# A change to a kernel

A Trainium2 kernel in Tile. Each change is traced through the code before it is run; then its result is given, and at the end why.

## The inputs

From the reference program:

~~~python
D_MODEL = 1024
BATCH = 1
SEQ = 1024
DEPTH = 1
GM_WIDTH = D_MODEL
GM_GROUPS = 8
GM_GROUP_DIM = GM_WIDTH // GM_GROUPS
GM_CHUNK = 128
SSM_D_INNER = 2 * D_MODEL
SSM_HEAD_DIM = 64
SSM_HEADS = SSM_D_INNER // SSM_HEAD_DIM
SSM_GROUPS = 8
SSM_HEADS_PER_GROUP = SSM_HEADS // SSM_GROUPS
SSM_STATE = 128
SSM_CONV = 4
SSM_CHUNK = 128
SSM_CONV_DIM = SSM_D_INNER + 2 * SSM_GROUPS * SSM_STATE
N_BRANCH = 2
SPLITS = (
    GM_WIDTH,
    2 * GM_WIDTH,
    3 * GM_WIDTH,
    3 * GM_WIDTH + SSM_D_INNER,
    3 * GM_WIDTH + SSM_D_INNER + SSM_CONV_DIM,
    3 * GM_WIDTH + SSM_D_INNER + SSM_CONV_DIM + SSM_HEADS,
    3 * GM_WIDTH + SSM_D_INNER + SSM_CONV_DIM + SSM_HEADS + D_MODEL,
)
N_IN = 3 * GM_WIDTH + SSM_D_INNER + SSM_CONV_DIM + SSM_HEADS + N_BRANCH * D_MODEL
EPS = 1e-6
kernel_name = "hybrid_gmlp_ssd_gated_merge"
_drawn_inputs = setup_inputs
def setup_inputs(seed: int = 0) -> dict:
    key = jax.random.key(seed)
    ks = jax.random.split(key, 24)
    nrm = jax.random.normal
    L, D = DEPTH, D_MODEL
    dt0 = jnp.exp(jax.random.uniform(ks[10], (L, SSM_HEADS), minval=np.log(1e-3), maxval=np.log(1e-1)))
    return {
        "x": nrm(ks[0], (BATCH, SEQ, D), jnp.float32),
        "c": nrm(ks[1], (BATCH, D), jnp.float32),
        "ada_w": nrm(ks[2], (L, D, 3 * D), jnp.float32) * D ** -0.5,
        "ada_b": 0.01 * nrm(ks[3], (L, 3 * D), jnp.float32),
        "norm_w": 1.0 + 0.1 * nrm(ks[4], (L, D), jnp.float32),
        "w_in": nrm(ks[5], (L, D, N_IN), jnp.float32) * D ** -0.5,
        "gm_ln_w": 1.0 + 0.1 * nrm(ks[6], (L, GM_WIDTH), jnp.float32),
        "gm_ln_b": 0.01 * nrm(ks[7], (L, GM_WIDTH), jnp.float32),
        "gm_ws": nrm(ks[8], (L, GM_GROUPS, GM_CHUNK, GM_CHUNK), jnp.float32) * GM_CHUNK ** -0.5,
        "gm_bs": 1.0 + 0.1 * nrm(ks[9], (L, GM_GROUPS, GM_CHUNK), jnp.float32),
        "conv_w": nrm(ks[11], (L, SSM_CONV, SSM_CONV_DIM), jnp.float32) * SSM_CONV ** -0.5,
        "conv_b": 0.01 * nrm(ks[12], (L, SSM_CONV_DIM), jnp.float32),
        "dt_bias": dt0 + jnp.log(-jnp.expm1(-dt0)),
        "a_log": jnp.log(jax.random.uniform(ks[13], (L, SSM_HEADS), minval=1.0, maxval=16.0)),
        "d_skip": 1.0 + 0.1 * nrm(ks[14], (L, SSM_HEADS), jnp.float32),
        "ssm_norm_w": 1.0 + 0.1 * nrm(ks[15], (L, SSM_D_INNER), jnp.float32),
        "w_proj_a": nrm(ks[16], (L, GM_WIDTH, D), jnp.float32) * GM_WIDTH ** -0.5,
        "w_proj_b": nrm(ks[17], (L, SSM_D_INNER, D), jnp.float32) * SSM_D_INNER ** -0.5,
        "w_out": nrm(ks[18], (L, D, D), jnp.float32) * D ** -0.5,
        "final_norm_w": 1.0 + 0.1 * nrm(ks[19], (D,), jnp.float32),
    }
def setup_inputs(seed=0):
    import zlib
    import numpy as np
    out = dict(_drawn_inputs(seed))
    spreads = {}
    factors = {'ada_b': 5.493,
     'gm_ln_w': 3.422,
     'gm_ln_b': 39.527,
     'conv_b': 24.003,
     'd_skip': 20.294,
     'gm_bs': 2.72}
    for name, (base, spread) in spreads.items():
        noise = np.random.default_rng([zlib.crc32(name.encode()), seed]).standard_normal(out[name].shape)
        drawn = base * np.exp(spread * noise) if base else spread * noise
        out[name] = __import__('jax').numpy.asarray(drawn.astype(out[name].dtype))
    for name, factor in factors.items():
        out[name] = (out[name] * factor).astype(out[name].dtype)
    return out
~~~

## The kernel

This version passes the check below. Parts that the changes do not touch are left out, as marked.

~~~python
from contextlib import ExitStack
import concourse.bass as bass
import concourse.tile as tile
from concourse import mybir
from concourse._compat import with_exitstack
from concourse.masks import make_identity
F32 = mybir.dt.float32
F32R = mybir.dt.float32r
I32 = mybir.dt.int32
AF = mybir.ActivationFunctionType
ALU = mybir.AluOpType
PSUM = bass.MemoryType.PSUM
DRAM = bass.MemoryType.DRAM
P = 128
D = 1024
S = 1024
KT = D // P
NCH = S // P
NG = 8
HPG = 4
NH = 32
HD = 64
EPS = 1e-6
COL_U, COL_V, COL_ZG = 0, 1024, 2048
COL_Z = 3072
COL_XBC = 5120
COL_DT = 9216
COL_GA, COL_GB = 9248, 10272
@with_exitstack
def hybrid_kernel(
    ctx: ExitStack,
    tc: tile.TileContext,
    x, c, ada_w, ada_b, norm_w, w_in, gm_ln_w, gm_ln_b, gm_ws, gm_bs, conv_w, conv_b,
    dt_bias, a_log, d_skip, ssm_norm_w, w_proj_a, w_proj_b, w_out, final_norm_w,
    out,
):
    nc = tc.nc
    V, A, G, PE = nc.vector, nc.scalar, nc.gpsimd, nc.tensor
    ctx.enter_context(nc.allow_non_contiguous_dma(reason="small parameter vectors"))
    x, out = x[0], out[0]
    ada_w, w_in, gm_ws, gm_bs = ada_w[0], w_in[0], gm_ws[0], gm_bs[0]
    w_proj_a, w_proj_b, w_out = w_proj_a[0], w_proj_b[0], w_out[0]
# ... lines 43 to 49 stand in the diff
    ya_d = [dt_([P, S], f"ya_d{g}") for g in range(NG)]
    mt_d = [dt_([P, S], f"mt_d{g}") for g in range(NG)]
    yb_d = [dt_([P, S], f"yb_d{n}") for n in range(2 * NG)]
    wo_d = [dt_([P, 7, 512], f"wo_d{k}") for k in range(4)]
    th_d = dt_([2 * D, S], "th_d")
    dt_d = dt_([P, 512], "dt_d")
    wb_d = [dram.tile([P, 5, 2, 512], F32, name=f"wb_d{k}", tag=f"wb_d{k}") for k in range(KT)]
    s_d = [dt_([P, 4, 6, 256], f"s_d{g}") for g in range(NG)]
    bt_d = [dt_([NCH, 4, 32, P], f"bt_d{g}") for g in range(NG)]
    const = ctx.enter_context(tc.tile_pool(name="const", bufs=1))
    def cst(shape, name, dt=F32):
        return const.tile(shape, dt, name=name, tag=name)
    edge = ctx.enter_context(tc.tile_pool(name="edge", bufs=1, side="right"))
    def edg(shape, name):
        return edge.tile(shape, F32, name=name, tag=name)
    pin = tc.keep_in_program_order
    def mm(acc, l, r, first=True, last=True):
        pin(PE.matmul(acc, l, r, start=first, stop=last))
    def tp(dst, src, idn):
        pin(PE.transpose(dst, src, idn))
    def f32(t):
        return t.bitcast(F32)
    def load(dst, src):
        pin(nc.sync.dma_start(dst, src))
    def store(dst, src):
        nc.scalar.dma_start(dst, src)
    ident = cst([P, P], "ident")
    make_identity(nc, ident)
    ones = cst([P, P], "ones")
    G.memset(ones, 1.0)
    tri = cst([P, P], "tri")
    G.affine_select(out=tri, in_=ones, compare_op=ALU.is_ge, fill=0.0, base=0,
                    pattern=[[1, P]], channel_multiplier=-1)
    nhalf = cst([P, NCH], "nhalf")
    V.memset(nhalf, -0.5)
    def rsqrt(dst, v, tmp):
        V.tensor_scalar(dst.bitcast(I32), v.bitcast(I32), -0.5, float(0x5F3759DF),
                        op0=ALU.mult, op1=ALU.add)
        for _ in range(3):
            V.tensor_mul(tmp, dst, dst)
            V.scalar_tensor_tensor(tmp, tmp, -0.5, v, op0=ALU.mult, op1=ALU.mult)
            V.scalar_tensor_tensor(dst, tmp, 1.5, dst, op0=ALU.add, op1=ALU.mult)
# ... lines 92 to 94 left out
    dtb = cst([P, NH], "dtb")
    abc = cst([P, NH], "abc")
    dskt = edg([P, 16], "dskt")
    dsk = cst([P, NH], "dsk")
    sc = edg([P, KT], "sc")
    dthq = cst([P, NCH * NH], "dthq")
    dde = cst([P, NCH * NH], "dde")
    nacs = cst([P, NCH * NH], "nacs")
    cd = cst([P, NCH * NH], "cd")
    ssq = cst([P, NG * NCH + 24], "ssq")
# ... lines 105 to 109 left out
    hpool = tc.tile_pool(name="hpool", bufs=1, reuse_waits="tile")
# ... lines 111 to 113 left out
    for nm in BN:
# ... lines 115 to 118 left out
    ps0 = tc.tile_pool(name="ps0", bufs=1, space=PSUM)
    psum0 = ps0.__enter__()
    def ax(name, tag="pm"):
        return psum0.tile([P, 512], F32, name=name, tag=tag, bufs=2 if tag == "px" else 1)
# ... lines 123 to 130 left out
    w4pool = tc.tile_pool(name="w4pool", bufs=1, side="right", reuse_waits="tile")
    w4p = w4pool.__enter__()
    w4 = [w4p, 6]
    def wide(name, dt=F32):
        return w4[0].tile([P, S], dt, name=name, tag="w4", bufs=w4[1])
    with tc.tile_pool(name="p0", bufs=1, reuse_waits="tile") as p0:
# ... lines 137 to 144 left out
        def aw_tile(n):
            return p0.tile([P, KT, 2, P], F32, name=f"aw{n}", tag="aw", bufs=2)
# ... lines 147 to 157 left out
        def load_pk():
            at = 0
            for src, n in [(c, 8), (norm_w, 8), (ada_b, 24)]:
                load(pk[at : at + n, :], src[0].rearrange("(r q) -> r q", q=P))
                at += n
        def load_aw(n):
# ... lines 164 to 166 left out
            for j in range(2):
                load(aw[n][:, :, j, :],
                     ada_w[:, j * D + k * P : j * D + (k + 1) * P].rearrange("(k p) c -> p k c", p=P))
        def load_w0(n):
            k = KS[n]
            raw = p0.tile([P, W0], F32, name=f"w0r{n}", tag="w0r", bufs=2)
            hi = p0.tile([P, W0], F32R, name=f"w0h{n}", tag="w0h", bufs=2)
            lo = p0.tile([P, W0], F32R, name=f"w0l{n}", tag="w0l", bufs=2)
            load(raw, w_in[k * P : (k + 1) * P, COL_GA : COL_GA + W0])
# ... lines 176 to 180 left out
        def load_x(ts):
            for t in ts:
                load(xt[t], x[t * P : (t + 1) * P, :])
# ... lines 184 to 190 left out
        wd = p0.tile([P, KT, NH], F32, name="wd", tag="wd")
        def late_loads():
            load(wd, w_in[:, COL_DT : COL_DT + NH].rearrange("(k p) c -> p k c", p=P))
        def warm(n):
            for _ in range(n):
                mm(pd[:, 0:P], ident, ones)
# ... lines 197 to 201 left out
        pin(V.scalar_tensor_tensor(sc, sc, 1.0, par[:, 0:8], op0=ALU.add, op1=ALU.mult))
        pin(V.tensor_scalar_mul(sc, sc, 0.5))
        pin(V.tensor_copy(scz[:, :, 0:1], sc.unsqueeze(2)))
        def matvec(n):
            pms[n] = pm = ax(f"pm{n}")
            for i in range(KT):
                q = i % 4
                mm(pm[32 * q : 32 * q + 32, 0:256], scz[:, i, :], aw[n][:, i].rearrange("p j c -> p (j c)"),
                   i < 4, i >= 4)
            row = p0.tile([P, 256], F32, name=f"row{n}", tag="row", bufs=2)
            pin(A.copy(row, pm[:, 0:256]))
            mds[n] = row
        def modulation_product(n):
            pm, row = pms[n], mds[n]
            for j in range(2):
                mm(pm[:, 256 + j : 257 + j], row[:, j * P : (j + 1) * P], ones[:, 0:1])
        def modulation(n):
            k, pm = KS[n], pms[n]
            md = p0.tile([P, 2], F32, name=f"md{n}", tag="md", bufs=3)
            pin(V.tensor_add(md[:, 0:1], pm[:, 256:257], par[:, 16 + k : 17 + k]))
            pin(V.scalar_tensor_tensor(md[:, 1:2], pm[:, 257:258], par[:, 24 + k : 25 + k], par[:, 8 + k : 9 + k],
                                       op0=ALU.add, op1=ALU.mult))
# ... lines 224 to 230 left out
        def rows_of_h(n, h):
            k, md, px = KS[n], mds[n], pxs[n, h]
            if k < 4 and h:
                b12 = wide(f"b12_{k}", F32R)
                hh, hl = b12[:, 0:512], b12[:, 512:1024]
            else:
                nm = ("b11" if k < 4 else ("b21", "b22")[h])
                hh, hl = bop[nm][0][k % 4], bop[nm][1][k % 4]
# ... lines 239 to 241 left out
            if n + h:
                for t in (hh, hf):
                    pin(A.activation(t, px, AF.Identity, scale=md[:, 1:2], bias=md[:, 0:1]))
            else:
                pin(V.tensor_scalar(hf, px, md[:, 1:2], md[:, 0:1], op0=ALU.mult, op1=ALU.add))
                pin(V.tensor_copy(hh, hf))
            pin(V.tensor_sub(hl, hf, f32(hh)))
            hhs[n, h] = (hh, hl)
# ... lines 250 to 259 left out
        def first_products(n):
            raw, wh, wl = wk[n]
            for h in halves(n):
                hh, hl = hhs[n, h]
                for lw, r in ((wh, hh), (wl, hh), (wh, hl)):
                    for i, c0 in enumerate((0, P)):
                        mm(accs[i][h], lw[:, c0 : c0 + P], r, n == 0 and lw is wh and r is hh,
                           n == KT - 1 and r is hl)
                        yield
        def dt_products(k):
            for q, (kk, h) in enumerate(((k, 0), (k + 4, 0), (k, 1), (k + 4, 1))):
                mm(pd[32 * q : 32 * q + 32, :], wd[:, kk, :], hfs[kk, h], k == 0, k == 3)
# ... lines 272 to 278 left out
        def factors(a, b):
            bs = slice(a, b)
            pin(V.tensor_scalar(sq0[:, bs], sq0[:, bs], 1.0 / D, EPS, op0=ALU.mult, op1=ALU.add))
            pin(G.tensor_tensor(rs[:, bs], sq0[:, bs], nhalf[:, bs], op=ALU.pow))
# ... lines 283 to 293 left out
        def square_v(t):
            pin(V.scalar_tensor_tensor(junk2, xt[t], 1.0, xt[t], op0=ALU.mult, op1=ALU.mult,
# ... lines 296 to 398 left out
    wpool = tc.tile_pool(name="wpool", bufs=1, reuse_waits="tile")
    wp = wpool.__enter__()
    wspool = tc.tile_pool(name="wspool", bufs=1, reuse_waits="tile")
    wsp = wspool.__enter__()
    gmpool = tc.tile_pool(name="gmpool", bufs=1, side="right", reuse_waits="tile")
    gm = gmpool.__enter__()
    gxpool = tc.tile_pool(name="gxpool", bufs=1, side="right", reuse_waits="tile")
    gx = gxpool.__enter__()
    def first_gate(i):
# ... lines 408 to 410 left out
        later(2 + i, store, th_d[i * P : (i + 1) * P, :], sg)
    def small_parameters():
        load(dtb, dt_bias.to_broadcast([P, NH]))
        load(abc, a_log.to_broadcast([P, NH]))
        load(dsk, d_skip.to_broadcast([P, NH]))
        pkb = wide("pkb").rearrange("p (i q) -> p i q", q=P)
        G.memset(pkb[:, 0], 0.0)
        at = 0
        for src, n in [(conv_b, 32), (ssm_norm_w, 16), (gm_ln_w, 8), (gm_ln_b, 8)]:
            load(pkb[at : at + n, 0], src[0].rearrange("(r q) -> r q", q=P))
            at += n
        load(pkb[:, 1], conv_w[0].rearrange("k (i q) -> (k i) q", q=P))
        later(4, small_parameters2, pkb)
    def small_parameters2(pkb):
# ... lines 425 to 429 left out
        for hh in range(2):
            part = slice(hh * HD, (hh + 1) * HD)
            V.tensor_copy(dskt[part, :], dsk.rearrange("p (i h) -> p i h", h=2)[part, :, hh])
    def first_dt():
        dtt = wide("dtt")[:, 0:512]
        pin(V.tensor_copy(dtt, pd))
        later(2, store, dt_d, dtt)
    def bank(name):
        if pairs_done:
            pairs_done.append(name)
            if len(pairs_done) % 4 == 2:
                return psum.tile([P, 512], F32, name=name, tag="px", bufs=2)
        return psum.tile([P, 512], F32, name=name, tag="bk", bufs=6)
# ... lines 443 to 452 left out
    def wt(name, tag, bufs, dt=F32R):
        return (wsp if tag == "ws" else wp).tile([P, 512], dt, name=name, tag=tag, bufs=bufs)
    def pair_weights(name, c1, c2):
        a = {}
        for nm, col, k0 in (("11", c1, 0), ("21", c2, 0), ("22", c2, 4), ("12", c1, 4)):
            a[nm] = t = wt(f"a{nm}{name}", "ws", 8, F32)
            load(t.rearrange("p (k c) -> p k c", k=4),
# ... lines 460 to 485 left out
    def pair(name, ops, done1, done2, after=None, whole=False):
        keep = pin if name in first_c1 and not p2r else lambda i: i
        after = after or (lambda n: None)
# ... lines 489 to 495 left out
        px = psum.tile([P, 512], F32, name=f"x{name}", tag="px", bufs=2)
# ... lines 497 to 500 left out
        py = bank(f"y{name}")
        product(py, ops["p5"], "t1")
        c2 = wide(f"c2{name}") if p2r else None
        p5 = c2[:, 512:1024] if p2r else gm.tile([P, 512], F32, name=f"p5{name}", tag="p5")
# ... lines 505 to 520 left out
        if p2r:
# ... lines 522 to 543 left out
    def dt_part1():
        dtt = wide("dtt2")
        load(dtt[:, 0:512], dt_d)
# ... lines 547 to 549 left out
    def dt_part1a(dtt, sm1, sm2):
        v3 = lambda t: t.rearrange("p (a b) -> p a b", a=NCH)
        bc = lambda t: t.unsqueeze(1).to_broadcast([P, NCH, NH])
        n = NCH * NH
        e, q, pl, dtr = (sm1[:, i] for i in range(4))
        dth, adt = sm2[:, 0], sm2[:, 1]
        pt = bank("pdtt")
# ... lines 557 to 559 left out
        pt4 = pt[:, 0:n].rearrange("p (h a c) -> p h a c", h=2, a=4)
        for a in range(4):
            mm(pt4[:, :, a, :], dtt[:, a * P : (a + 1) * P], dtt[:, 512:576])
        V.tensor_tensor(v3(dtr), v3(pt[:, 0:n]), bc(dtb), op=ALU.add)
        V.scalar_tensor_tensor(e, dtr, -1.0, dtr, op0=ALU.mult, op1=ALU.max)
        A.activation(e, e, AF.Exp, scale=-1.0)
        later(2, dt_part1b, e, q, pl, dtr, dth, adt)
    def dt_part1b(e, q, pl, dtr, dth, adt):
        V.tensor_scalar_add(q, e, 2.0)
        V.reciprocal(q, q)
        V.tensor_mul(e, e, q)
        V.tensor_mul(q, e, e)
        V.tensor_scalar_mul(pl, q, 1.0 / 19)
        later(2, dt_part1c, e, q, pl, dtr, dth, adt, (17, 15, 13, 11))
    def dt_part1c(e, q, pl, dtr, dth, adt, ms):
        for m in ms:
            V.scalar_tensor_tensor(pl, pl, 1.0 / m, q, op0=ALU.add, op1=ALU.mult)
        if ms[-1] == 11:
            later(2, dt_part1c, e, q, pl, dtr, dth, adt, (9, 7, 5, 3))
        else:
            later(2, dt_part1d, e, pl, dtr, dth, adt)
    def dt_part1d(e, pl, dtr, dth, adt):
        v3 = lambda t: t.rearrange("p (a b) -> p a b", a=NCH)
        bc = lambda t: t.unsqueeze(1).to_broadcast([P, NCH, NH])
        V.scalar_tensor_tensor(pl, pl, 1.0, e, op0=ALU.add, op1=ALU.mult)
        V.tensor_scalar(dtr, dtr, 0.0, 0.5, op0=ALU.max, op1=ALU.mult)
        V.tensor_add(dth, dtr, pl)
        pin(A.activation(abc, abc, AF.Exp))
        pin(V.tensor_scalar_mul(abc, abc, -2.0))
        V.tensor_mul(v3(adt), v3(dth), bc(abc))
        V.tensor_scalar_mul(dthq, dth, 2.0)
        later(8, dt_part2, dth, adt)
    def dt_part2(dth, adt):
        n = NCH * NH
        pa = bank("pacs")
        mm(pa[:, 0:n], tri, adt)
        mm(pa[:, n : 2 * n], ones, adt)
        V.tensor_scalar_mul(nacs, pa[:, 0:n], -1.0)
        A.activation(cd, pa[:, n : 2 * n], AF.Exp)
        V.tensor_add(dde, pa[:, n : 2 * n], nacs)
        A.activation(dde, dde, AF.Exp)
        V.tensor_mul(dde, dde, dthq)
        later(3, dt_part3)
    def dt_part3():
        act = wide("act")[0:NH, :]
        for q in range(2):
            pt = bank(f"pact{q}")
# ... lines 607 to 616 stand in the diff
        load(wsn, gm_ws.rearrange("g t s -> t g s"))
        G.affine_select(out=wsn, in_=wsn, compare_op=ALU.is_ge, fill=0.0, base=0,
                        pattern=[[0, NG], [-1, P]], channel_multiplier=1)
        later(4, mix_weights2, wsn)
    def mix_weights2(wsn):
        nonlocal wst
        wst = gx.tile([P, NG, P], F32, name="wst", tag="wst")
        for q in range(2):
            pw = bank(f"pw{q}")
            for i in range(4):
                tp(pw[:, i * P : (i + 1) * P], wsn[:, q * 4 + i, :], ident)
            V.tensor_copy(wst[:, q * 4 : q * 4 + 4, :], pw.rearrange("p (a b) -> p a b", a=4))
        later(3, mix_weights3)
    def parts_of(src, name):
        hi, lo, one = wide(f"{name}h", F32R), wide(f"{name}l", F32R), wide(f"{name}1", F32R)[:, 0:P]
        V.tensor_copy(one, ones)
        A.copy(hi, src)
        V.tensor_sub(lo, src, f32(hi))
        return one, hi, lo
    def mix_weights3():
        later(2, mix_weights4, *parts_of(wst.rearrange("p a b -> p (a b)"), "ws"))
    def mix_weights4(one, hi, lo):
        for q in range(2):
            pr = bank(f"prs{q}")
            for n, t in enumerate((hi, lo)):
                mm(pr, one, t[:, q * 512 : (q + 1) * 512], n == 0, n == 1)
            for i in range(4):
                g = q * 4 + i
                gs = slice(g * P, (g + 1) * P)
                V.scalar_tensor_tensor(bsb[:, gs], pr[:, i * P : (i + 1) * P], lnb[:, g : g + 1], bsb[:, gs],
                                       op0=ALU.mult, op1=ALU.add)
    gacc = [None]
    def gate_part(ks):
        if gacc[0] is None:
            gacc[0] = wide("gacc")
        for k in ks:
            w = wide(f"ag{k}")
            load(w, ada_w[k * P : (k + 1) * P, 2048:3072])
            if k == 0:
                V.tensor_scalar_mul(gacc[0], w, sc[:, k : k + 1])
            else:
                V.scalar_tensor_tensor(gacc[0], w, sc[:, k : k + 1], gacc[0], op0=ALU.mult, op1=ALU.add)
        if ks[-1] == KT - 1:
            gb = gm.tile([P, D], F32, name="gb", tag="bsb")
            load(gb, ada_b[:, 2048:3072].to_broadcast([P, D]))
# ... lines 662 to 664 left out
    def gate_part3(gb, one, hi, lo):
        for n in range(2):
            pg = bank(f"pg{n}")
            ns = slice(n * 512, (n + 1) * 512)
            for m, t in enumerate((hi, lo)):
                mm(pg, one, t[:, ns], m == 0, m == 1)
# ... lines 671 to 675 left out
    def gated_weights(gb, i):
# ... lines 677 to 680 left out
        for b, (r, c) in enumerate(((0, 1), (0, 0), (1, 0), (1, 1))):
            load(r4[:, b], w_out[(j + 4 * r) * P : (j + 4 * r + 1) * P, cols[c]])
# ... lines 683 to 696 left out
    def gated_store(i, t, a, b):
        j, q = divmod(i, 2)
        store(wo_d[j][:, a:b, q * 256 : (q + 1) * 256], t)
# ... lines 700 to 702 left out
    def wb_load(i):
        k, j = halves_b[i]
        wbr[i] = raw = pre.tile([P, 4, 2 * P], F32, name=f"wbr{i}", tag="wbr")
        for k0, t in ((k, raw[:, 0:4:3]), (k + KT, raw[:, 1:3])):
            load(t, w_proj_b[k0 * P : (k0 + 1) * P, :].rearrange("p (b j c) -> p j b c", b=2, j=2)[:, j])
# ... lines 708 to 711 left out
    def wb_low(i, hl, at, n, t):
        k, j = halves_b[i]
        V.tensor_sub(hl[:, :, 1], t, f32(hl[:, :, 0]))
        store(wb_d[k][:, at : at + n, :, j * 2 * P : (j + 1) * 2 * P], f32(hl))
# ... lines 716 to 727 left out
    def v_block():
# ... lines 729 to 733 left out
        def quadrant(nm, k):
            r, c = {"11": (0, 0), "21": (0, 1), "22": (4, 1), "12": (4, 0)}[nm]
            w = wt(f"av{nm}_{k}", "ws", 8, F32)
            load(w, w_in[(r + k) * P : (r + k + 1) * P, COL_V + c * 512 : COL_V + (c + 1) * 512])
# ... lines 738 to 778 left out
        ps = {"x": [psum.tile([P, 512], F32, name=f"vx{j}", tag="px", bufs=2) for j in range(2)]}
# ... lines 780 to 785 left out
        def finished(nm, i):
# ... lines 787 to 789 left out
            for j in range(2):
                V.bn_stats(bst[:, rows + j, c, :], w[:, j * 512 : (j + 1) * 512])
                store(v_d[4 * c : 4 * c + 4].rearrange("g p q -> p g q")[:, :, (rows + j) * P : (rows + j + 1) * P],
# ... lines 793 to 808 left out
        for u, (nm, k) in enumerate(units):
# ... lines 810 to 838 left out
    def v_stats():
# ... lines 840 to 843 left out
        V.scalar_tensor_tensor(vr[:, 2, :], mv[:, :, 0], -1.0, vr[:, 1, :], op0=ALU.mult, op1=ALU.mult)
    vns = {}
    def mix_load(g):
        vns[g] = vn = wide(f"vm{g}")
        load(vn, v_d[g])
# ... lines 849 to 851 left out
    def mix(g):
# ... lines 853 to 855 left out
        for q in range(2):
            pm = bank(f"mix{g}_{q}")
            for i in range(4):
                ch = 4 * q + i
                mm(pm[:, i * P : (i + 1) * P], vn[:, ch * P : (ch + 1) * P], wst[:, g, :])
            V.scalar_tensor_tensor(
                ya[:, q * 512 : (q + 1) * 512].rearrange("p (a b) -> p a b", a=4),
                pm.rearrange("p (a b) -> p a b", a=4), lnw[:, g : g + 1],
                bsb[:, gs].unsqueeze(1).to_broadcast([P, 4, P]), op0=ALU.mult, op1=ALU.add)
# ... lines 865 to 870 left out
    def u_done(g):
        def done(cu):
            A.activation(cu, cu, AF.Gelu_apprx_tanh)
            V.tensor_mul(cu, cu, vns[g])
            store(ya_d[g], cu)
        return done
    def conv_done(i, g, r):
        def done(cc):
            ac = wide(f"ac{i}")
            A.activation(ac, cc, AF.Identity, scale=conv_wt[:, 3, i : i + 1], bias=conv_bt[:, i : i + 1])
            for s in (1, 2, 3):
                V.scalar_tensor_tensor(ac[:, s:], cc[:, : S - s], conv_wt[:, 3 - s, i : i + 1], ac[:, s:],
                                       op0=ALU.mult, op1=ALU.add)
            A.activation(ac, ac, AF.Silu)
            store(s_d[g][:, :, r, :], ac.rearrange("p (s t) -> p s t", s=4))
# ... lines 886 to 888 left out
    def turned(g, cc, ac):
        V.transpose(cc, ac)
        for n in range(4):
            ns = slice(32 * n, 32 * n + 32)
            store(bt_d[g].rearrange("c b t n -> t (c b) n")[:, :, ns], cc[ns].rearrange("p (b n) -> p b n", n=32))
    def z_done(g, j):
        def done(cz):
            A.activation(cz, cz, AF.Silu)
            store(s_d[g][:, :, 4 + j, :], cz.rearrange("p (s t) -> p s t", s=4))
        return done
    def gate_done(i):
        def done(cg):
            A.activation(cg, cg, AF.Tanh, scale=0.5)
            store(th_d[i * P : (i + 1) * P, :], cg)
# ... lines 903 to 907 left out
    for g in range(NG):
# ... lines 909 to 911 left out
                      conv_done(2 * g, g, 2), conv_done(2 * g + 1, g, 3), None))
    light = []
    for g in range(NG):
        light.append((f"z{g}", COL_Z + 2 * g * P, COL_Z + (2 * g + 1) * P, z_done(g, 0), z_done(g, 1), None))
    gpairs = []
    for i in range(2, 16, 2):
        gpairs.append((f"g{i}", gcol(i), gcol(i + 1), gate_done(i), gate_done(i + 1), None))
    for g in range(NG):
        jobs.append(convs.pop(0))
        jobs.append((f"uz{g}", COL_ZG + g * P, COL_U + g * P, zg_done(g), u_done(g), g))
    light = [p for q in zip(light, gpairs[:5] + [None] * 3) for p in q if p]
    while convs:
        jobs.append(convs.pop(0))
        for _ in range(1 if len(convs) in (1, 4, 7) else 2):
            jobs.append(light.pop(0))
    tail = gpairs[5:]
    def fac(t, g, s):
        return t.rearrange("p (c h) -> p c h", h=NH)[:, 2 * s : 2 * s + 2, HPG * g : HPG * (g + 1)]
    NSET = 5
    nstep = [0]
    work, last, posts = [], {}, []
    def link(key, f):
        if key in last:
            with tc.issue_after(last[key]):
                i = f()
        else:
            i = f()
        last[key] = i.ins
        return i
    def beside_step():
        for w in work:
            if w[0] <= slot[0]:
                work.remove(w)
                w[1](*w[2:])
                return
    class Group:
        def __init__(self, g):
            self.g, self.pre, self.st, self.yz, self.y, self.bn = g, {}, None, {}, {}, {}
        def fetch(self, s):
            g, nm = self.g, f"{self.g}_{s}"
# ... lines 952 to 966 stand in the diff
            load(bn, bt_d[self.g][2 * s : 2 * s + 2].rearrange("c b t n -> (b t) c n"))
            self.bn[s] = bn.rearrange("p c n -> p (c n)")
        def mask(self, s):
# ... lines 970 to 985 stand in the diff
            sl, dcy, ea = self.pre[s]
# ... lines 987 to 999 stand in the diff
                                    fac(f, g, s).unsqueeze(3).to_broadcast([P, 2, HPG, HD]), op=ALU.mult))
                xs.append(t)
            self.pre[s] = (sl, dcy, self.bn.pop(s), xs[0], xs[1], ea)
        def front(self, s):
            g, nm = self.g, f"{self.g}_{s}"
            sl, dcy, bn, xd, xe, ea = self.pre[s]
            yi = bank(f"yi{nm}")
# ... lines 1007 to 1014 stand in the diff
            sp = bank(f"sp{nm}")
            two = s < NCH // 2 - 1
            self.sts = [self.st]
            for i in range(2 if two else 1):
                mm(sp[:, i * 256 : (i + 1) * 256], bn[:, i * P : (i + 1) * P], xe[:, i * 256 : (i + 1) * 256])
            self.add_state(s, 0, sp)
            if two:
                self.mul_state(s, 1)
            y1 = turn(y1_r, f"y1{nm}", F32).rearrange("p (j t) -> p j t", j=2)
            for j in range(2):
                link("V", lambda: V.scalar_tensor_tensor(y1[:, j], sl[:, 2 + j], dskt[:, 2 * g + j : 2 * g + j + 1],
                                           yi[:, j * 256 : (j + 1) * 256], op0=ALU.mult, op1=ALU.add))
            self.y[s] = y1
            if two:
                self.add_state(s, 1, sp)
        def mul_state(self, s, i):
            n = order.index((self.g, s))
            self.next = (st1[n % 2], st2[n % 3])[i]
            if self.st is not None:
                v3 = lambda t: t.rearrange("p (h w) -> p h w", h=HPG)
                link("G", lambda: G.tensor_mul(v3(self.next), v3(self.st),
                                 fac(cd, self.g, s)[:, i].unsqueeze(2).to_broadcast([P, HPG, HD])))
        def add_state(self, s, i, sp):
            if self.st is None:
                self.mul_state(s, i)
                link("V", lambda: V.tensor_copy(self.next, sp[:, 0:256]))
            else:
                link("V", lambda: V.tensor_add(self.next, self.next, sp[:, i * 256 : (i + 1) * 256]))
            self.st = self.next
            self.sts.append(self.st)
        def back(self, s):
            sl = self.pre[s][0]
            yn = bank(f"yn{self.g}_{s}")
            for i in range(2):
                if self.sts[i] is not None:
                    for j in range(2):
                        mm(yn[:, j * 256 + i * P : j * 256 + (i + 1) * P], self.sts[i][:, j * P : (j + 1) * P],
                           sl[:, 0, i * P : (i + 1) * P])
            self.evacuate(s, self.y.pop(s), yn)
            if s % 2:
                self.post(s // 2)
        def evacuate(self, s, y1, yn):
            g, nm = self.g, f"{self.g}_{s}"
            sl, ea = self.pre[s][0], self.pre[s][5]
# ... lines 1059 to 1068 stand in the diff
            g = self.g
            for j in range(2):
                store(yb_d[2 * g + j][:, q * 512 : (q + 1) * 512], self.yz[q][:, j])
            yz = self.yz[q]
            if g < NG - 2 or q == 0:
                later(8, self.squares, q, [yz[:, j] for j in range(2)])
            else:
                later(3, self.late_squares)
        def late_squares(self):
            self.late = [turn(r, f"lq{self.g}{j}", F32) for j, r in enumerate((ym_r, y1_r))]
            for j in range(2):
                link("A", lambda: A.activation(self.late[j], self.yz[1][:, j], AF.Square))
            later(1, self.late_sum)
        def late_sum(self):
            link("G", lambda: G.tensor_add(self.late[0], self.late[0], self.late[1]))
        def squares(self, q, sq):
            for j in range(2):
                link("A", lambda: A.activation(sq[j], sq[j], AF.Square))
            work.append((slot[0] + 3, self.sum, q, sq))
        def sum(self, q, sq):
            link("G", lambda: G.tensor_add(sq[0], sq[0], sq[1]))
            later(2, posts.append, (self, q, sq[:1]))
        def post2(self, q, sq):
            g = self.g
            late = g >= NG - 2 and q
            pq, row = rows_bank[0](f"pq{g}_{q}"), (cwt, tri)[g % 2]
            for i in range(4):
                mm(pq[32 * i : 32 * i + 32, 0:P], ones[:, 0:32], sq[0][:, i * P : (i + 1) * P])
            keep = pin if late else lambda i: i
            with tc.high_priority():
                keep(V.tensor_scalar(row, pq[:, 0:P], 1.0 / 256, EPS, op0=ALU.mult, op1=ALU.add))
            keep((nc.gpsimd if late else nc.scalar).dma_start(ms_d[g][:, q * 512 : (q + 1) * 512].rearrange("o (i p) -> (o i) p", p=P),
                                     row[0:P:32, :]))
            if q == 1 and not late:
                later(3, self.post3)
        def columns(self):
            return ssq[:, self.g * NCH : (self.g + 1) * NCH]
        def post3(self):
            load(self.columns(), ms_d[self.g].rearrange("o (p c) -> (o p) c", p=P))
            if self.g < NG - 2:
                work.append((slot[0] + 3, self.root))
        def root(self):
            f = lambda: G.tensor_tensor(self.columns(), self.columns(), nhalf, op=ALU.pow)
            if self.g < NG - 2:
                link("G", f)
                later(3, self.post4)
            else:
                f()
        def post4(self):
            store(rs_d[self.g].rearrange("o (p c) -> (o p) c", p=P), self.columns())
    groups = [Group(g) for g in range(NG)]
    rows_bank = [bank]
    order = [(2 * r + j, s) for r in range(NG // 2) for s in range(4) for j in range(2)]
    done_f, done_m, done_d, done_t = [0], [0], [0], [0]
    def fetch(n):
        while done_f[0] < min(n, len(order)):
            g, s = order[done_f[0]]
            groups[g].fetch(s)
            done_f[0] += 1
    def turned_b(n):
        while done_t[0] < min(n, len(order)):
            g, s = order[done_t[0]]
            groups[g].turned(s)
            done_t[0] += 1
    def masks(n):
        while done_m[0] < min(n, len(order)):
            g, s = order[done_m[0]]
            groups[g].mask(s)
            done_m[0] += 1
    def decays(n):
        while done_d[0] < min(n, len(order)):
            g, s = order[done_d[0]]
            groups[g].decay(s)
            done_d[0] += 1
    def start_ssd():
        fetch(2)
        turned_b(3)
        for n in range(2):
            later(3 + 5 * n, masks, n + 1)
            later(4 + 5 * n, decays, n + 1)
            g, s = order[n]
            later(13 + n, groups[g].prep, s)
    def stats():
        v_stats()
        mix_load(0)
    later(216, dt_part1)
    later(25, small_parameters)
    later(30, mix_weights)
    for k in range(KT):
        later(68 + 10 * k, gate_part, [k])
    yas, was, war, ya_raw, ya_tags = [], {}, {}, {}, {}
    room = [f"{nm}{v}{k}" for nm in BN for v in "hl" for k in range(4)]
    def take(name, tag=None, dt=F32R):
# ... lines 1162 to 1164 left out
    def turn(r, name, dt=F32R):
        tags, at = r
        at[0] += 1
        return take(name, tags[(at[0] - 1) % len(tags)], dt)
    def ya_load(k):
        ya_tags[k] = tags = [room.pop(0) for _ in range(4)]
        yh, yl = ([take(f"y{v}{k}{i}", tags[2 * n + i]) for i in range(2)] for n, v in enumerate("hl"))
        for i in range(2):
            load(f32(yl[i]), ya_d[k][:, i * 512 : (i + 1) * 512])
# ... lines 1174 to 1181 left out
    def wa_load(dd):
        war[dd] = []
        for i in range(2):
            wr = turn(war_r[0], f"wa{dd}_{i}", F32)
            load(wr.rearrange("p (k c) -> p k c", k=4),
                 w_proj_a[i * 512 : (i + 1) * 512, dd * P : (dd + 1) * P].rearrange("(k p) c -> p k c", p=P))
            war[dd].append(wr)
    def wa_block(dd):
        was[dd] = []
        for i, wr in enumerate(war.pop(dd)):
            wh, wl = turn(wah_r[0], f"wah{dd}_{i}"), turn(wal_r[0], f"wal{dd}_{i}")
# ... lines 1193 to 1222 left out
    p2r = ps1 = psum = None
    def open_banks():
        nonlocal ps1, psum
        ps0.__exit__(None, None, None)
        ps1 = tc.tile_pool(name="ps1", bufs=1, space=PSUM, reuse_waits="tile")
# ... lines 1228 to 1230 left out
    for n, (name, _, _, d1, d2, g) in enumerate(todo):
        if n == 0:
            later(5, stats)
        if n == NPRE:
            gxpool.__exit__(None, None, None)
            prepool = tc.tile_pool(name="prepool", bufs=1, side="right", reuse_waits="tile")
# ... lines 1237 to 1242 left out
        if n == len(jobs):
# ... lines 1244 to 1248 left out
            p2rpool = tc.tile_pool(name="p2r", bufs=1, side="right", reuse_waits="tile")
            p2r = p2rpool.__enter__()
            w4[:] = [p2r, 4]
# ... lines 1252 to 1254 left out
        if n + 2 == len(todo):
            wspool.__exit__(None, None, None)
            p2xpool = tc.tile_pool(name="p2x", bufs=1, side="right", reuse_waits="tile")
            p2x = p2xpool.__enter__()
            start_ssd()
        if g is not None:
            later(1 if g else 3, mix, g)
            if g + 1 < NG:
# ... lines 1263 to 1269 left out
    p2qpool = tc.tile_pool(name="p2q", bufs=1, side="right", reuse_waits="tile")
    p2q = p2qpool.__enter__()
    def proj_a():
        for dd in range(KT):
# ... lines 1274 to 1276 left out
            for h in range(2):
                th = turn(tha_r, f"tha{dd}_{h}", F32)
                load(th, th_d[dd * P : (dd + 1) * P, h * 512 : (h + 1) * 512])
                ths.append(th)
                pms.append(bank(f"pma{dd}_{h}"))
            for k in range(KT):
# ... lines 1283 to 1285 left out
                for n, (lw, r) in enumerate(((wh, yh), (wh, yl), (wl, yh))):
                    for h in range(2):
                        mm(pms[h], lw[:, ks], r[h], k + n == 0, k == KT - 1 and n == 2)
# ... lines 1289 to 1294 left out
            for h in range(2):
                keep(V.scalar_tensor_tensor(ths[h], ths[h], 1.0, pms[h], op0=ALU.add, op1=ALU.mult))
# ... lines 1297 to 1300 left out
    tha_r, ea_r, y1_r, ym_r = (ring(c) for c in (4, 3, 2, 2))
# ... lines 1302 to 1362 left out
    room.extend(ea_r[0] + [st_tag])
# ... lines 1364 to 1367 left out
    def big(name, dt=F32):
        pool, tag, b = ((p2r, "dcy", 2), (p2q, "dcy", 3), (p2q, "dcy", 3), (p2q, "dcy", 3), (p2r, "w4", 4),
                        (p2r, "w4", 4), (p2r, "dcy", 2), (p2r, "w4", 4), (p2r, "w4", 4))[big_r[0] % 9]
        big_r[0] += 1
        return pool.tile([P, S], dt, name=name, tag=tag, bufs=b)
# ... lines 1373 to 1381 left out
    def gate_slot(name):
        n_gate[0] += 1
        pool, tag, b = ((p2r, "ea", 2), (p2x, "xe", 3), (p2x, "xd", 3), (p2x, "xe", 3), (p2x, "xd", 3), (p2x, "xe", 3),
                        (p2x, "xd", 3), (p2r, "ea", 2))[n_gate[0] % 8]
        return pool.tile([P, 512], F32, name=name, tag=tag, bufs=b)
# ... lines 1387 to 1391 left out
    def y_load(n, h):
        hs = slice(h * 512, (h + 1) * 512)
        if n % 2 == 0:
            rbs[n // 2, h] = rb = turn(rb_r, f"rb{n}_{h}", F32)
            load(rb, rs_d[n // 2][:, hs].to_broadcast([P, 512]))
        yt[n, h] = t = slot_tile(f"yn{n}_{h}")
        load(t, yb_d[n][:, hs])
    def y_norm(n, h):
        t = yt[n, h]
        f = lambda: V.scalar_tensor_tensor(t, t, snw[:, n : n + 1], rbs[n // 2, h], op0=ALU.mult, op1=ALU.mult)
        if n < 4 and h == 0:
            link("V", f)
# ... lines 1404 to 1408 left out
    def loads(u):
        nm, k = units[u]
        if nm in fresh:
# ... lines 1412 to 1414 left out
        if nm in WB:
            load(f32(t), wb_d[k][:, WB[nm]])
        else:
            raws[u] = raw = gate_slot(f"{nm}r{k}") if nm == "p1" else slot_tile(f"{nm}r{k}")
            n = k if nm == "p1" else KT + k
            load(raw, w_proj_b[n * P : (n + 1) * P, 0:512])
    def operands(u):
        nm, k = units[u]
        if nm in fresh:
# ... lines 1424 to 1434 left out
        hi, lo = turn(bh_r, f"{nm}bh{k}"), turn(bl_r, f"{nm}bl{k}")
# ... lines 1436 to 1441 left out
        if nm not in WB:
# ... lines 1443 to 1445 left out
        if nm == "p5":
            give(f"yn{k}_1")
        elif nm == "p7":
            give(f"yn{k}_0")
        elif nm == "p2":
            give(f"p2r{k}")
            V.tensor_sub(b21, b21, b22)
            give(f"yn{KT + k}_1")
        elif nm == "p4":
            give(f"yn{KT + k}_0")
    def multiply(u, ps):
        nm, k = units[u]
# ... lines 1458 to 1465 left out
    def gate_load(b, h):
        hs = slice(h * 512, (h + 1) * 512)
        th, ma = gate_slot(f"tg{b}_{h}"), gate_slot(f"ma{b}_{h}")
        load(th, th_d[(KT + b) * P : (KT + b + 1) * P, hs])
        load(ma, mt_d[b][:, hs])
        gates[b, h] = th, ma
    places, m_sl = [], [(p2r, 2), (p2q, 3), (p2q, 3), (p2q, 3), (p2r, 2)]
    def place(name):
        if not places and m_sl:
            pool, b = m_sl.pop(0)
            t = pool.tile([P, 3, 512], F32R, name=f"m{name}", tag="sl", bufs=b)
# ... lines 1477 to 1486 left out
    def split(nm, j, last=True):
# ... lines 1488 to 1495 left out
    def merged(b, h, c, name):
# ... lines 1497 to 1499 left out
        V.scalar_tensor_tensor(dst, th, 1.0, acc, op0=ALU.add, op1=ALU.mult)
        V.tensor_add(dst, dst, ma)
        nm = (("a11", "a21"), ("a12", "a22"))[b // 4][h]
# ... lines 1503 to 1519 left out
    def wo_load(nm, j):
        wor[nm, j] = t = slot_tile(f"wl{nm}{j}", F32R)
        load(f32(t), wo_d[j][:, WO[nm]])
# ... lines 1523 to 1528 left out
    def row_load(t):
        rows[t] = big(f"r{t}")
        load(rows[t], x[t * P : (t + 1) * P, :])
# ... lines 1532 to 1551 left out
    ps3 = tc.tile_pool(name="ps3", bufs=1, space=PSUM, reuse_waits="tile")
# ... lines 1553 to 1558 left out
    for u, (nm, k) in enumerate(units):
# ... lines 1560 to 1568 left out
        if nm == "p1" and k == 2:
            for tags, _ in (y1_r, ym_r):
                room.extend(tags)
        if nm == "p1" and k in (1, 4):
            for late in groups[NG - 2 :]:
                late.post4() if k == 4 else late.post3()
            if k == 1:
                for late in groups[NG - 2 :]:
# ... lines 1577 to 1585 left out
        if nm in ("p7", "p2", "p4") and k % 2 == (nm != "p4"):
# ... lines 1587 to 1609 left out
    def inv_root(n, w):
        t, y, v = (dde[:, 8 * i + n : 8 * i + n + w] for i in range(3))
        V.tensor_add(t, part[:, n : n + w], part[:, 8 + n : 8 + n + w])
        V.tensor_scalar(t, t, 1.0 / D, EPS, op0=ALU.mult, op1=ALU.add)
        V.tensor_scalar(y.bitcast(I32), t.bitcast(I32), -0.5, float(0x5F3759DF), op0=ALU.mult, op1=ALU.add)
        V.tensor_scalar_mul(v, t, -0.5)
        for _ in range(3):
            V.tensor_mul(t, y, y)
            V.tensor_mul(t, t, v)
            V.scalar_tensor_tensor(y, t, 1.5, y, op0=ALU.add, op1=ALU.mult)
        return y
    def out_products(ps, nm, bn, j, t, cs, first):
        tsl = slice(t * P, (t + 1) * P)
        (ah, al), (bh, bl) = opa[nm, j], [p[0] for p in opb[bn, j]]
        for n, (a, b) in enumerate(((ah, bh), (ah, bl), (al, bh))):
            pin(PE.matmul(ps, a[:, tsl], b[:, cs], start=first and n + j == 0, stop=n == 2 and j == 3,
# ... lines 1626 to 1629 left out
    def collect(t, c, ps, done):
# ... lines 1631 to 1634 left out
        if done:
            A.activation(junk, r[:, cs], AF.Square, accum_out=part[:, 8 * c + t : 8 * c + t + 1])
            if c and t < 4:
                G.tensor_mul(r[:, cs], r[:, cs], fnw[:, cs])
    def finish(t, y):
        r = rows[t]
        if t < 4:
            pin(A.mul(r[:, 512:1024], r[:, 512:1024], y))
            pin(V.scalar_tensor_tensor(r[:, 0:512], r[:, 0:512], y, fnw[:, 0:512], op0=ALU.mult, op1=ALU.mult))
        else:
            V.scalar_tensor_tensor(r, r, y, fnw, op0=ALU.mult, op1=ALU.mult)
        nc.sync.dma_start(out[t * P : (t + 1) * P, :], r)
    def root(t):
        v, y = (dde[:, 8 * i + t : 8 * i + t + 1] for i in range(2))
        pin(V.tensor_add(v, part[:, t : t + 1], part[:, 8 + t : 9 + t]))
        pin(V.tensor_scalar(v, v, 1.0 / D, EPS, op0=ALU.mult, op1=ALU.add))
        pin(G.tensor_tensor(y, v, nhalf[:, 0:1], op=ALU.pow))
# ... lines 1652 to 1661 left out
    for nm, bn, pn, first, t0, c, done in PRODUCTS:
# ... lines 1663 to 1676 left out
        if nm == "a11":
# ... lines 1678 to 1682 left out
            for t in range(4):
                collect(t0 + t, c, ps[t], done)
            fnw = big("fnw")
            load(fnw, final_norm_w.unsqueeze(0).to_broadcast([P, D]))
# ... lines 1687 to 1689 left out
        for t in range(4):
# ... lines 1691 to 1694 left out
            collect(t0 + t, c, ps[t], done)
# ... lines 1696 to 1725 left out
    pin(G.tensor_mul(r[:, lo], r[:, lo], fnw[:, lo]))
# ... lines 1727 to 1730 left out
    pin(V.tensor_scalar(v, part[:, 3:4], dde[:, 33:34], 1.0 / D, op0=ALU.add, op1=ALU.mult))
    pin(G.tensor_tensor(y, v, nhalf[:, 0:1], op=ALU.pow))
    pin(A.mul(r[:, 512:1024], r[:, 512:1024], y))
    nc.scalar.dma_start(out[3 * P : 4 * P, 512:1024], r[:, 512:1024])
    pin(V.scalar_tensor_tensor(r[:, hi], r[:, hi], y, fnw[:, hi], op0=ALU.mult, op1=ALU.mult))
# ... lines 1736 to 1765 left out
~~~

## The check

Each version is built for the chip and then run in the instruction-level simulator with its race detector on. The run must end, and the outputs must be finite and agree with the reference within bounds. A version can fail by a data race, a semaphore race, a deadlock, NaN or inf, wrong values, a read of memory that it has not written, or a refusal by the build. The simulator fills memory that was never written with NaN and refuses most reads of bytes that still belong to an earlier tile. Tile gives a tile its slot at its first write; tiles of one tag take their slots in the order in which the code first writes them, while other ready work may be reordered; a deadlock over slots is found when the kernel is built.

## Change 1, to the kernel above

~~~diff
--- before.py
+++ after.py
@@ -43,7 +43,7 @@
     dram = ctx.enter_context(tc.tile_pool(name="dram", bufs=1, space=DRAM))
     def dt_(shape, name):
         return dram.tile(shape, F32, name=name, tag=name)
-    acs_d = dt_([NG, 4, HPG, 256], "acs_d")
+    acs_d = dt_([NG, 4, 2, HPG, P], "acs_d")
     rs_d = [dt_([1, S], f"rs_d{g}") for g in range(NG)]
     ms_d = [dt_([1, S], f"ms_d{g}") for g in range(NG)]
     v_d = dt_([NG, P, NCH * P], "v_d")
@@ -607,10 +607,12 @@
             for i in range(4):
                 ch = q * 4 + i
                 tp(pt[0:NH, i * P : (i + 1) * P], nacs[:, ch * NH : (ch + 1) * NH], ident)
-            V.tensor_scalar_mul(act[:, q * 512 : (q + 1) * 512], pt[0:NH, :], -1.0)
+            for s in range(2 * q, 2 * q + 2):
+                V.tensor_scalar_mul(act[:, s * 256 : (s + 1) * 256].rearrange("p (u i l) -> p u i l", u=2, i=2),
+                                    pt[0:NH, s % 2 * 256 : (s % 2 + 1) * 256].rearrange("p (i u l) -> p u i l", u=2, i=2), -1.0)
         for g in range(NG):
-            store(acs_d[g].rearrange("s h t -> h s t"),
-                  act[HPG * g : HPG * (g + 1), :].rearrange("h (s t) -> h s t", s=4))
+            store(acs_d[g].rearrange("s u h t -> h (s u) t"),
+                  act[HPG * g : HPG * (g + 1), :].rearrange("h (s t) -> h s t", s=8))
     def mix_weights():
         load(bsb, gm_bs.rearrange("g t -> (g t)").unsqueeze(0).to_broadcast([P, D]))
         wsn = wide("wsn").rearrange("p (g s) -> p g s", g=NG)
@@ -952,15 +954,18 @@
             n = nstep[0] % NSET
             nstep[0] += 1
             pool, b = (p2r, 2) if n < 2 else (p2q, NSET - 2)
-            dcy = pool.tile([P, HPG, 2, P], F32, name=f"dcy{nm}", tag="dcy", bufs=b)
-            load(dcy.rearrange("p h i l -> p (h i l)"),
-                 acs_d[g, s].rearrange("h t -> (h t)").unsqueeze(0).to_broadcast([P, HPG * 256]))
+            dcy = pool.tile([P, 2, HPG, 2, HD], F32, name=f"dcy{nm}", tag="dcy", bufs=b)
+            load(dcy[0:HD].rearrange("p u h i l -> p (u h i l)"),
+                 acs_d[g, s].rearrange("u h t -> (u h t)").unsqueeze(0).to_broadcast([HD, HPG * 256]))
+            load(dcy[HD:P, 1].rearrange("p h i l -> p (h i l)"),
+                 acs_d[g, s, 1].rearrange("h t -> (h t)").unsqueeze(0).to_broadcast([HD, HPG * P]))
             sl = pool.tile([P, 6, 256], F32, name=f"sl{nm}", tag="sl", bufs=b)
             load(sl, s_d[g][:, s])
             if n < 2:
-                ea = p2r.tile([P, 2, 256], F32, name=f"ea{nm}", tag="ea", bufs=2)
+                ea = p2r.tile([P, 512], F32, name=f"ea{nm}", tag="ea", bufs=2)
             else:
-                ea = turn(ea_r, f"ea{nm}", F32).rearrange("p (j t) -> p j t", j=2)
+                ea = turn(ea_r, f"ea{nm}", F32)
+            ea = ea.rearrange("p (u j t) -> p u j t", u=2, j=2)
             self.pre[s] = (sl, dcy, ea)
         def turned(self, s):
             bn = p2x.tile([P, 2, P], F32, name=f"bn{self.g}_{s}", tag="bn", bufs=3)
@@ -970,16 +975,16 @@
             sl, dcy, ea = self.pre[s]
             for hh in range(2):
                 link("A", lambda: A.activation(ea[hh * HD : (hh + 1) * HD],
-                                               dcy.rearrange("p (j e) i l -> p e j (i l)", e=2)[hh * HD : (hh + 1) * HD, hh],
+                                               dcy.rearrange("p u (j e) i l -> p e u j (i l)", e=2)[0:HD, hh],
                                                AF.Exp))
-            d8 = dcy.rearrange("p h i l -> p (h i) l")
+            d8 = dcy.rearrange("p u h i l -> p u (h i) l")
             link("G", lambda: G.affine_select(out=d8, in_=d8, compare_op=ALU.is_ge, fill=-1e30, base=0,
-                                pattern=[[0, 2 * HPG], [1, P]], channel_multiplier=-1))
+                                pattern=[[HD, 2], [0, 2 * HPG], [1, HD]], channel_multiplier=-1))
         def decay(self, s):
             dcy, sub = self.pre[s][1], fac(nacs, self.g, s)
             for i in range(2):
                 for h in range(HPG):
-                    link("A", lambda: A.activation(dcy[:, h, i, :], dcy[:, h, i, :], AF.Exp,
+                    link("A", lambda: A.activation(dcy[:, :, h, i, :], dcy[:, :, h, i, :], AF.Exp,
                                                    bias=sub[:, i, h : h + 1]))
         def prep(self, s):
             g, nm = self.g, f"{self.g}_{s}"
@@ -987,13 +992,15 @@
             px, pc = bank(f"px{nm}"), bank(f"pc{nm}")
             for i in range(2):
                 tsl = slice(i * P, (i + 1) * P)
-                mm(pc[:, i * P : (i + 1) * P], sl[:, 1, tsl], sl[:, 0, tsl])
+                mm(pc[:, 0:256].rearrange("p (u i l) -> p i u l", u=2, i=2)[:, i], sl[:, 1, tsl],
+                   sl[:, 0, tsl].rearrange("p (u l) -> p u l", u=2))
                 tp(px[:, i * 256 : i * 256 + P], sl[:, 2, tsl], ident)
                 tp(px[:, i * 256 + P : i * 256 + 256], sl[:, 3, tsl], ident)
             x4 = px.rearrange("p (i h w) -> p i h w", i=2, h=HPG)
             xs = []
-            d3 = dcy.rearrange("p h i l -> p h (i l)")
-            link("V", lambda: V.tensor_tensor(d3, d3, pc[:, 0:256].unsqueeze(1).to_broadcast([P, HPG, 256]), op=ALU.mult))
+            d3 = dcy.rearrange("p u h i l -> p u h (i l)")
+            link("V", lambda: V.tensor_tensor(d3, d3, pc[:, 0:256].rearrange("p (u t) -> p u t", u=2).unsqueeze(2).to_broadcast(
+                [P, 2, HPG, P]), op=ALU.mult))
             for v, f in (("xd", dthq), ("xe", dde)):
                 t = p2x.tile([P, 512], F32, name=f"{v}{nm}", tag=v, bufs=3)
                 link("V", lambda: V.tensor_tensor(t.rearrange("p (i h w) -> p i h w", i=2, h=HPG), x4,
@@ -1007,8 +1014,8 @@
             for i in range(2):
                 for h in range(HPG):
                     j, hh = h // 2, h % 2
-                    mm(yi[hh * HD : (hh + 1) * HD, j * 256 + i * P : j * 256 + (i + 1) * P],
-                       xd[:, i * 256 + h * HD : i * 256 + (h + 1) * HD], dcy[:, h, i, :])
+                    mm(yi[hh * HD : (hh + 1) * HD, j * 256 + i * P : j * 256 + (i + 1) * P].rearrange("p (u l) -> p u l", u=2),
+                       xd[:, i * 256 + h * HD : i * 256 + (h + 1) * HD], dcy[:, :, h, i, :])
             while posts:
                 p, q, sq = posts.pop(0)
                 p.post2(q, sq)
@@ -1059,10 +1066,12 @@
             if s % 2 == 0:
                 self.yz[s // 2] = p2r.tile([P, 2, 512], F32, name=f"yz{nm}", tag="w4", bufs=4)
             yz = self.yz[s // 2][:, :, (s % 2) * 256 : (s % 2 + 1) * 256]
-            m = turn(ym_r, f"ym{nm}", F32).rearrange("p (j t) -> p j t", j=2)
+            m = turn(ym_r, f"ym{nm}", F32)
             t0 = 0 if s else P
-            link("V", lambda: V.tensor_tensor(m[:, :, t0:], yn.rearrange("p (j l) -> p j l", j=2)[:, :, t0:], ea[:, :, t0:],
-                                op=ALU.mult))
+            cuts = lambda t: t.rearrange("p (n u l) -> p u n l", u=2, l=HD)[:, :, (0 if s else 1) : 4 : (1 if s else 2)]
+            eau = ea.rearrange("p u j (i l) -> p u (j i) l", i=2)[:, :, (0 if s else 1) : 4 : (1 if s else 2)]
+            link("V", lambda: V.tensor_tensor(cuts(m), cuts(yn), eau, op=ALU.mult))
+            m = m.rearrange("p (j t) -> p j t", j=2)
             link("G", lambda: G.tensor_add(y1[:, :, t0:], y1[:, :, t0:], m[:, :, t0:]))
             link("G", lambda: G.tensor_mul(yz, y1, sl[:, 4:6]))
         def post(self, q):
~~~

### Trace

1. Hunks in order.
- `acs_d`: DRAM shape becomes [NG, 4, 2, HPG, P], same size.
- `dt_part3`: `act` is written in (u i l) order per 256 columns, from PSUM `pt`; the store to `acs_d` is re-cut.
- `fetch`: `dcy` (tag "dcy") becomes [P, 2, HPG, 2, HD], filled by two loads; `ea` is viewed as (u j t).
- `mask`: Exp into `ea` now reads `dcy[0:HD]`; the `affine_select` pattern gains a u term.
- `decay`: Exp on `dcy[:, :, h, i, :]`.
- `prep`: matmul output in bank `pc` is strided; the `d3` multiply is 4-D.
- `front`: `yi` output and the `dcy` moving operand are (u l).
- `evacuate`: the product `m = yn * ea` goes through `cuts` and `eau`.

2. `act` and `acs_d`. `pt` column c holds chunk 4q + c//128, position c%128. For q=0, s=0 reads `pt[:, 0:256]` and s=1 reads 256:512; for q=1, s=2 reads 0:256 (chunks 4, 5) and s=3 reads 256:512 (chunks 6, 7). Input "(i u l)" has chunk i, half u. The output lands at s*256 + u*128 + i*64 + l. All 1024 columns of `act` are written. The store views `act` as 8 pieces of 128 with index (s u); in `acs_d[g]` s steps 1024 and u steps 512, so (s u) merges with step 512. Then `acs_d[g, s, u, h, i*64+l]` is the cumulative sum of head 4g+h, chunk 2s+i, time u*64+l. The layout is consistent.

3. Size of `dcy`: 2*4*2*64 = 1024 fp32, 4096 bytes per partition, as the old 4*2*128. `ea` stays 512 fp32. No pool grows.

4. Who writes `dcy` before its first read? The old load, `to_broadcast([P, HPG * 256])`, filled all 128 partitions and 1024 columns. The new loads are:
- `load(dcy[0:HD]..., ...to_broadcast([HD, HPG * 256]))`: partitions 0 to 63, columns 0 to 1023.
- `load(dcy[HD:P, 1]..., ...to_broadcast([HD, HPG * P]))`: partitions 64 to 127, columns 512 to 1023.
Partitions 64 to 127, columns 0 to 511 (u=0, bytes 0 to 2047) get no load. `fetch` has no memset. That block is source position 64 to 127 against time 0 to 63, entirely above the causal diagonal.

5. Does anything read that block before it is written? The first user in `mask` is the Exp into `ea`, whose input is `[0:HD, hh]`: partitions 0 to 63 only, fully loaded. The second is
`G.affine_select(out=d8, in_=d8, ..., fill=-1e30, ...)` with `d8 = dcy.rearrange("p u h i l -> p u (h i) l")`, unsliced: 128 partitions by 2 by 8 by 64. Its `in_` operand names the unloaded block. The predicate is 64u + l - p >= 0. At u=0, p=64, l=63 it gives -1; at p=127, l=0 it gives -127. Every element of the block takes the fill, so the loaded value would not matter to the result. The input pattern still covers those bytes, and this instruction is the first to touch them under the tile's name.

6. What do those bytes hold on each trip? `start_ssd` calls `fetch(2)`: order[0] = (0,0) with n=0 and order[1] = (1,0) with n=1, both in `p2r`, tag "dcy", bufs 2. `p2r` is opened with `side="right"` at `n == len(jobs)`, after `gxpool.__exit__`, also a right-side pool; the exact addresses depend on lines left out. So on the first two trips the block is either an earlier pool's bytes or never written. Trips n=2, 3, 4 take the three `p2q` slots. The sixth fetch, order[5] = (1,2), has n = 5 % 5 = 0 and is the third tile of the two-slot `p2r` tag, so it reuses the slot of `dcy0_0`. That tile had all 1024 columns written by `affine_select`, `decay` and the `d3` multiply. The new tile `dcy1_2` rewrites three quarters by DMA. The fourth quarter still belongs to `dcy0_0` when `mask` reads `d8`. The last fetch, index 31, has n=1 and the same pattern. The check refuses most reads of bytes that belong to an earlier tile; that condition is met at the sixth step at the latest, on every schedule.

7. Could NaN show instead? If the first slots were never-written memory, they hold NaN, but the select discards them for -1e30. `decay` then computes exp(-1e30 + bias) = 0. No NaN leaves the select; the fault stays the read itself.

8. `ea`. `"p u (j e) i l -> p e u j (i l)"` with head h = 2j+e gives [64, 2, 2, 128] for `hh`; the output `ea[hh*HD:(hh+1)*HD]` is [64, u, j, 128]. For hh=1 ScalarE reads partitions 0 to 63 and writes 64 to 127. Both are quadrant starts; the Trainium skill does not say whether an activation may shift partitions. Every partition of the broadcast holds equal values, so head 2j+hh reaches the rows where `yi` and `yn` keep it. Both halves of `ea` are written in full.

9. `prep`. For i=0 the output covers `pc` columns 0:64 and 128:192; for i=1, 64:128 and 192:256. All within one bank, 128 columns per matmul, each with `first=True, last=True`. The Trainium skill, page "PSUM — Partial Sum Buffer", states that the first flag clears written-bits and leaves data. Nothing accumulates, so the i=0 columns survive. `pc[:, 0:256]` is then (u i l), matching `d3` as (u, h, (i l)) with h broadcast. The multiply takes one PSUM input. Values agree with the old layout.

10. `front`. The moving operand `dcy[:, :, h, i, :]` steps u by 512 within a partition, streams t = u*64+l, and the output view (u l) is contiguous 128 columns. `yi` keeps its old layout. The matmul contracts all 128 partitions, where the masked block is zero.

11. `evacuate`. `yn` column j*256 + i*128 + u*64 + l gives n = 2j+i; `eau` has "(j i)" equal to the same n. For s=0 the slice 1:4:2 takes n=1, 3, the i=1 blocks that `back` wrote, since `self.sts[0]` is None. `m` is written at 128:256 and 384:512, exactly `m[:, :, t0:]` with t0=128. For s=1 to 3 all four n are written and read. Closed.

12. Weighing. The re-layout is arithmetically consistent in steps 2, 8, 9, 10 and 11, and space is unchanged. The build carries some risk from the partition-shifted activation and the strided matmul output, with no printed rule against either. The certain finding is steps 4 to 6: `affine_select` reads `dcy[64:128, 0]`, which no load of that tile writes, while the bytes belong to an earlier tile or were never written. The forecast is a refusal of that read in `mask`, probably on the first step and by the sixth at the latest.

Verdict before the run: it reads memory that it has not written, or goes out of bounds (chance of passing: 9 in 100).

### Result

The version read memory that it had not written, or went out of bounds.

~~~text
RuntimeError: Attempt to read data for sbuf tensor dcy0_0_7955 (id: 1335) accessed memory that's potentially conflicting with
  - ac15_7661 (line 135, id: 1284)
~~~

## Trying a fix

Step 6 found this fault on the first trip: affine_select, first built for dcy0_0, reads partitions 64 to 127 at u=0. No load writes that block, and its bytes still belong to ac15, tile of a likely closed pool. It needs a write before the select.

~~~diff
--- before.py
+++ after.py
@@ -978,4 +978,5 @@
                                                dcy.rearrange("p u (j e) i l -> p e u j (i l)", e=2)[0:HD, hh],
                                                AF.Exp))
+            link("V", lambda: V.memset(dcy[HD:P, 0], -1e30))
             d8 = dcy.rearrange("p u h i l -> p u (h i) l")
             link("G", lambda: G.affine_select(out=d8, in_=d8, compare_op=ALU.is_ge, fill=-1e30, base=0,
~~~

The memset writes the 512 columns that the loads leave out, so all 1024 are written before the select reads them. VectorE makes this a cross-engine dependency, not one between Pool cores. Space is unchanged. New risks are the memset's own wait on the older tile's release and its place in the V chain. The strided bank pc has not run yet. A pass is likelier than not. Chance of passing: 76 in 100.

The patched version passed the check.

The run confirms that one write of `dcy[HD:P, 0]` before the select satisfies the check; it was not run on a chip. By the code the patch only quiets the check: the select replaced the block already, so values are as before. It adds a VectorE write to each of the 32 masks, and orders each in the V chain and before its select. With -1e30 in place, `affine_select` could skip that quarter; this is untested.

## Why change 1 failed

The deciding rule is the check's: most reads of bytes that still belong to an earlier tile are refused, whether or not the value is used. Before the change the load `to_broadcast([P, HPG * 256])` wrote the whole tile. The select gives every element of the block its fill, so by the code only the checker objects, though no run on a chip is shown.

The trace in hindsight. Steps 4 and 5 decided it, and they hold: the quarter `dcy[HD:P, 0]` has no load, and `affine_select` reads the unsliced `d8`. Step 6 rested on left-out lines for the addresses of `p2r`; the message settles that doubt for the first trip, so the sixth-fetch argument was not needed. Step 7 assumed that the select discards a NaN in its input, which no run shows; in the patched version the block holds a finite -1e30 before the select. The doubts of steps 8 and 12 about the partition-shifted activation and the strided matmul output are settled for the build and the simulator, because the patched version keeps those lines; on a chip they are not run.

To carry over. When a load that filled a whole tile is cut down to skip a masked region, list the partitions and columns that stay unwritten and compare them with the input pattern of every instruction that reads the tile before they are written. A select that replaces those elements still names them as input, and a freshly allocated tile holds an earlier tile's bytes or never-written memory there.
